# A change to a kernel

A Trainium2 kernel in raw Bass for eight cores. Each change is traced through the code before it is run; then its result is given, and at the end why.

## The inputs

From the reference program:

~~~python
D_MODEL = 1024
BATCH = 8
SEQ = 2048
DEPTH = 2
DEC_BATCH = 128
DEC_SEQ = 4
N_META = 16
D_MIX = D_MODEL
D_MLSTM = D_MIX // 2
D_LRU = D_MIX - D_MLSTM
MLSTM_HEADS = 4
MLSTM_HEAD_DIM = D_MLSTM // MLSTM_HEADS
LRU_BLOCKS = 8
LRU_BLOCK_DIM = D_LRU // LRU_BLOCKS
CONV_WIDTH = 4
LRU_C = 8.0
CHUNK = 64
D_FF = ((8 * D_MODEL // 3 + 127) // 128) * 128
EPS = 1e-6
SPLITS = [D_MLSTM, 2 * D_MLSTM, 3 * D_MLSTM, 4 * D_MLSTM, 4 * D_MLSTM + MLSTM_HEADS,
          4 * D_MLSTM + 2 * MLSTM_HEADS, 4 * D_MLSTM + 2 * MLSTM_HEADS + D_LRU]
D_IN = 4 * D_MLSTM + 2 * MLSTM_HEADS + 2 * D_LRU
def setup_inputs(seed: int = 0) -> dict:
    key = jax.random.key(seed)
    ks = jax.random.split(key, 40)
    f32 = jnp.float32
    def nrm(k, shape, scale):
        return jax.random.normal(k, shape, f32) * scale
    H, dh = MLSTM_HEADS, MLSTM_HEAD_DIM
    a_c = jax.random.uniform(ks[0], (DEPTH, D_LRU), f32, minval=0.9, maxval=0.999)
    s = a_c ** (1.0 / LRU_C)
    lru_lambda = jnp.log(s) - jnp.log1p(-s)
    b_gates = jnp.concatenate([nrm(ks[1], (DEPTH, H), 0.1),
                               3.0 + 3.0 * jax.random.uniform(ks[2], (DEPTH, H), f32)], axis=-1)
    return {
        'x_prompt': nrm(ks[3], (BATCH, SEQ, D_MODEL), 1.0),
        'x_sample': nrm(ks[4], (DEC_BATCH, DEC_SEQ, D_MODEL), 1.0),
        'state_mlstm_C': nrm(ks[5], (DEPTH, DEC_BATCH, H, dh, dh), 0.1),
        'state_mlstm_n': nrm(ks[6], (DEPTH, DEC_BATCH, H, dh), 0.5),
        'state_mlstm_m': nrm(ks[7], (DEPTH, DEC_BATCH, H), 1.0),
        'state_lru_h': nrm(ks[8], (DEPTH, DEC_BATCH, D_LRU), 0.5),
        'state_conv': nrm(ks[9], (DEPTH, DEC_BATCH, CONV_WIDTH - 1, D_LRU), 1.0),
        'meta_tokens': nrm(ks[10], (N_META, D_MODEL), 1.0),
        'g_ff1': 1.0 + nrm(ks[11], (DEPTH, D_MODEL), 0.02),
        'w_ff1_gate': nrm(ks[12], (DEPTH, D_MODEL, D_FF), D_MODEL ** -0.5),
        'w_ff1_up': nrm(ks[13], (DEPTH, D_MODEL, D_FF), D_MODEL ** -0.5),
        'w_ff1_down': nrm(ks[14], (DEPTH, D_FF, D_MODEL), D_FF ** -0.5),
        'g_mix': 1.0 + nrm(ks[15], (DEPTH, D_MODEL), 0.02),
        'w_in': nrm(ks[16], (DEPTH, D_MODEL, D_IN), D_MODEL ** -0.5),
        'b_gates': b_gates,
        'conv_w': nrm(ks[17], (DEPTH, CONV_WIDTH, D_LRU), CONV_WIDTH ** -0.5),
        'conv_b': nrm(ks[18], (DEPTH, D_LRU), 0.02),
        'w_rg_a': nrm(ks[19], (DEPTH, LRU_BLOCKS, LRU_BLOCK_DIM, LRU_BLOCK_DIM), LRU_BLOCK_DIM ** -0.5),
        'b_rg_a': nrm(ks[20], (DEPTH, D_LRU), 0.02),
        'w_rg_x': nrm(ks[21], (DEPTH, LRU_BLOCKS, LRU_BLOCK_DIM, LRU_BLOCK_DIM), LRU_BLOCK_DIM ** -0.5),
        'b_rg_x': nrm(ks[22], (DEPTH, D_LRU), 0.02),
        'lru_lambda': lru_lambda,
        'g_mlstm_out': 1.0 + nrm(ks[23], (DEPTH, D_MLSTM), 0.02),
        'g_lru_out': 1.0 + nrm(ks[24], (DEPTH, D_LRU), 0.02),
        'w_out': nrm(ks[25], (DEPTH, D_MIX, D_MODEL), D_MIX ** -0.5),
        'g_ff2': 1.0 + nrm(ks[26], (DEPTH, D_MODEL), 0.02),
        'w_ff2_gate': nrm(ks[27], (DEPTH, D_MODEL, D_FF), D_MODEL ** -0.5),
        'w_ff2_up': nrm(ks[28], (DEPTH, D_MODEL, D_FF), D_MODEL ** -0.5),
        'w_ff2_down': nrm(ks[29], (DEPTH, D_FF, D_MODEL), D_FF ** -0.5),
        'g_final': 1.0 + nrm(ks[30], (D_MODEL,), 0.02),
    }
~~~

## The kernel

This version passes the check below. Parts that the changes do not touch are left out, as marked.

~~~python
import numpy as np
import concourse.bass as bass
import concourse.mybir as mybir
from concourse.bass_utils import run_bass_kernel_spmd
F32 = mybir.dt.float32
BF16 = mybir.dt.bfloat16
AF = mybir.ActivationFunctionType
ALU = mybir.AluOpType
NCORES = 8
D = 1024
NKC = 8
SEQ = 2048
NMETA = 16
TP = NMETA + SEQ
NSQ = 16
NST = 4
NS = NSQ * NST
T = TP + NS
DFF = 2816
NJ = DFF // 128
NJP = NJ // 2
H = 4
DH = 128
DLRU = 512
DEPTH = 2
EPS = 1e-6
TILES = [(0, 512), (512, 512), (1024, 512), (1536, 512), (2048, 80)]
NTL = len(TILES)
CHUNKS = [(128 * c, 128) for c in range(16)] + [(2048, 16), (TP, NS)]
NCH = len(CHUNKS)
GROUPS = [[0, 1, 2], [3, 4, 5], [6, 7, 8], [9, 10]]
KSCALE = DH ** -0.5
def _vec_layout():
    off = {}
    n = 0
    for l in range(DEPTH):
        for nm, w in (("g_ff1", 8), ("g_mix", 8), ("g_ff2", 8), ("conv_w", 16), ("conv_b", 4),
                      ("b_rg_a", 4), ("b_rg_x", 4), ("lru_lambda", 4), ("g_lru_out", 4),
                      ("b_i", 1), ("b_f", 1)):
            off[(nm, l)] = n
            n += w
    off[("g_final", 0)] = n
    n += 8
    return off, n
VOFF, NV = _vec_layout()
# ... lines 46 to 48 left out
        self.done = sem
# ... lines 50 to 52 left out
    def tick(self, *label):
        self.n += 1
        if label:
            self.labels[label] = self.n
        return 1
    def note(self, *label):
        self.labels[label] = self.n
    def at(self, *label):
        return self.labels.get(label, 0)
    def wait_ge(self, sem, value):
        if value > self.passed.get(id(sem), 0):
            self.passed[id(sem)] = value
            self.e.wait_ge(sem, value)
class Slot:
    def __init__(self, sem):
        self.done = sem
        self.n = 0
    def tick(self):
        self.n += 1
        return 16
# ... lines 73 to 76 left out
def _emit(labels):
    nc = bass.Bass("TRN2", target_bir_lowering=False)
    I = lambda nm, shp: nc.dram_tensor(nm, list(shp), F32, kind="ExternalInput").ap()
    O = lambda nm, shp: nc.dram_tensor(nm, list(shp), F32, kind="ExternalOutput").ap()
    xT_d = I("xT", [128, NKC, T])
# ... lines 82 to 98 left out
    yT_d = O("yT", [128, NKC, T])
# ... lines 100 to 108 left out
    pe = Line(nc.tensor, nc.alloc_semaphore("pe_done"), labels["pe"])
    act = Line(nc.scalar, nc.alloc_semaphore("act_done"), labels["act"])
    dve = Line(nc.vector, nc.alloc_semaphore("dve_done"), labels["dve"])
    pool = Line(nc.gpsimd, nc.alloc_semaphore("pool_done"), labels["pool"])
    sp = Line(nc.sync, nc.alloc_semaphore("sp_done"), labels["sp"])
    slot = lambda nm: Slot(nc.alloc_semaphore(nm))
    d_vec, d_cf, d_gml = slot("d_vec"), slot("d_cf"), slot("d_gml")
    d_x = [slot(f"d_x{k}") for k in range(NKC)]
    d_y = [slot(f"d_y{k}") for k in range(NKC)]
    d_r8 = [slot(f"d_r8_{i}") for i in range(3)]
    d_r4 = [slot(f"d_r4_{i}") for i in range(3)]
    d_wg, d_wrg, d_m0, d_pm, d_om = slot("d_wg"), slot("d_wrg"), slot("d_m0"), slot("d_pm"), slot("d_om")
# ... lines 121 to 125 left out
    def SB(nm, shp, dt=F32):
        n = 1
        for s in shp[1:]:
            n *= s
        n *= 2 if dt == BF16 else 4
        t = nc.alloc_sbuf_tensor_at(nm, list(shp), dt, offset=top[0])
        top[0] += n + (-n) % 32
        return t
    ps = [nc.alloc_psum_tensor(f"ps{i}", [128, 512], F32) for i in range(8)]
    x = SB("x", [128, NKC, T])
    xn = SB("xn", [128, NKC, T], BF16)
# ... lines 137 to 140 left out
    R8 = [SB(f"r8_{i}", [128, NKC, 512], BF16) for i in range(3)]
    epsc = SB("epsc", [128, 1])
    ones_f4 = SB("ones_f4", [H, 128])
    stage0 = top[0]
    sq = SB("f_sq", [128, NKC, 512], BF16)
    rs = [SB("f_rs0", [128, 512]), SB("f_rs1", [128, 512])]
    hg = SB("f_h", [128, 6, T], BF16)
    sg = [SB("f_sg0", [128, 512]), SB("f_sg1", [128, 512])]
# ... lines 149 to 153 left out
    dcs = SB("m_dcs", [128, H, NSQ])
    dcsT = SB("m_dcsT", [NSQ, H])
    stage1 = top[0]
    msq = SB("r_sq", [128, NKC, 512], BF16)
    mrs = [SB("r_rs0", [128, 512]), SB("r_rs1", [128, 512])]
    top[0] = stage1
    wg = SB("r_wg", [128, NKC, 8], BF16)
    R1 = SB("r_R1", [H, T])
    R2 = SB("r_R2", [H, T])
    R3 = SB("r_R3", [H, T])
    nbf = SB("r_nbf", [H, 1])
# ... lines 165 to 171 left out
    NB = 5
# ... lines 173 to 218 left out
    ones_b = cb[:, 320:448]
# ... lines 220 to 222 left out
    def V(nm, l, j=0, n=1, rows=128):
        o = VOFF[(nm, l)] + j
        return vec[0:rows, o:o + n]
    def w_gu(l, f, jp):
        return l * 30 + f * 19 + jp
    def w_in(l, h):
        return l * 30 + 11 + h
# ... lines 230 to 233 left out
    def r8_has(i):
        return d_r8[i % 3].done, 16 * (i // 3 + 1)
    def w_dn(l, f, jp):
        return (l * 2 + f) * NJP + jp
    def r4_has(i):
        return d_r4[i % 3].done, 16 * (i // 3 + 1)
    def stage_end(q, *stage):
        q.note("end", *stage)
        for o in (pe, act, dve):
            if o.e is not q.e:
                q.wait_ge(o.done, o.at("end", *stage))
        l = stage[0]
        if stage[1] == "gates":
            q.wait_ge(d_pm.done, 16 * (l + 1))
            q.wait_ge(d_om.done, 16 * (l + 1))
        if stage[1] == "heads":
            q.wait_ge(d_pct.done, 16 * H * (l + 1))
            q.wait_ge(d_on.done, 16 * H * (l + 1))
            q.wait_ge(d_oc.done, 16 * H * (l + 1))
        if stage[1] == "out":
            q.wait_ge(d_oh.done, 16 * (l + 1))
            q.wait_ge(d_ph.done, 16 * (l + 1))
            q.wait_ge(d_pcv.done, 16 * 4 * (l + 1))
            q.wait_ge(d_ocv.done, 16 * 4 * (l + 1))
    def pe_norm(key):
        for ti, (c0, n) in enumerate(TILES):
            pe.wait_ge(act.done, act.at("sq", key, ti))
            q_ = msq if key[1] == "mix" else sq
            for kc in range(NKC):
                i = pe.e.matmul(ps[ti][:, 0:n], lhsT=ones_b, rhs=q_[:, kc, 0:n], start=(kc == 0), stop=(kc == NKC - 1))
            i.then_inc(pe.done, pe.tick("nmm", key, ti))
    def ffn_bank(g):
        return 5 + sum(20 * len(p) + 8 * NTL for p in GROUPS[:g])
    def pe_ffn(l, f):
        pe_norm((l, f))
        for g, pairs in enumerate(GROUPS):
            nj = 2 * len(pairs)
            U = nj * NTL
            b0 = ffn_bank(g)
            for pi, jp in enumerate(pairs):
                wt = R8[w_gu(l, f, jp) % 3]
                pe.wait_ge(*r8_has(w_gu(l, f, jp)))
                for jj in range(2):
                    for ti, (c0, n) in enumerate(TILES):
                        u = (2 * pi + jj) * NTL + ti
                        pg, pu = ps[(b0 + 2 * u) % 8], ps[(b0 + 2 * u + 1) % 8]
                        if g == 0 and u < NTL:
                            pe.wait_ge(dve.done, dve.at("xn", (l, f), ti))
                        if u >= 4:
                            pe.wait_ge(dve.done, dve.at("hg", l, f, g, u - 4))
                        elif g > 0:
                            pe.wait_ge(dve.done, dve.at("x+", l, f, g - 1, 33 + 2 * u))
                        else:
                            pe.wait_ge(act.done, act.at("nln", (l, f), u + 1))
                        for kc in range(NKC):
                            i = pe.e.matmul(pg[:, 0:n], lhsT=wt[:, kc, jj * 128:(jj + 1) * 128],
                                            rhs=xn[:, kc, c0:c0 + n], start=(kc == 0), stop=(kc == NKC - 1))
                        i.then_inc(pe.done, pe.tick("gate", l, f, g, u))
                        for kc in range(NKC):
                            i = pe.e.matmul(pu[:, 0:n], lhsT=wt[:, kc, 256 + jj * 128:256 + (jj + 1) * 128],
                                            rhs=xn[:, kc, c0:c0 + n], start=(kc == 0), stop=(kc == NKC - 1))
                        i.then_inc(pe.done, pe.tick("up", l, f, g, u))
                pe.note("used8", w_gu(l, f, jp))
            for jp in pairs:
                pe.wait_ge(*r4_has(w_dn(l, f, jp)))
            for ti, (c0, n) in enumerate(TILES):
                for m in range(NKC):
                    d = ti * NKC + m
                    pt = ps[(b0 + 2 * U + d) % 8]
                    pe.wait_ge(dve.done, dve.at("hg", l, f, g, U - 5 + ti))
                    if d >= 8:
                        pe.wait_ge(dve.done, dve.at("x+", l, f, g, d - 8))
                    else:
                        pe.wait_ge(dve.done, dve.at("hg", l, f, g, U - 4 + d // 2))
                    for jl in range(nj):
                        wt = R4[w_dn(l, f, pairs[jl // 2]) % 3]
                        i = pe.e.matmul(pt[:, 0:n], lhsT=wt[:, jl % 2, m * 128:(m + 1) * 128], rhs=hg[:, jl, c0:c0 + n],
                                        start=(jl == 0), stop=(jl == nj - 1))
                    i.then_inc(pe.done, pe.tick("down", l, f, g, d))
            for jp in pairs:
                pe.note("used4", w_dn(l, f, jp))
        stage_end(pe, l, f)
    def pe_gates(l):
        pe.wait_ge(d_wg.done, 16 * (l + 1))
        for ti, (c0, n) in enumerate(TILES):
            pi_, pf_ = ps[(5 + 2 * ti) % 8], ps[(6 + 2 * ti) % 8]
            pe.wait_ge(dve.done, dve.at("xn", (l, "mix"), ti))
            if ti == 4:
                pe.wait_ge(act.done, act.at("ef", l, 0))
            else:
                pe.wait_ge(act.done, act.at("nln", (l, "mix"), ti + 1))
            for kc in range(NKC):
                pe.e.matmul(pi_[0:H, 0:n], lhsT=wg[:, kc, 0:4], rhs=xn[:, kc, c0:c0 + n], start=(kc == 0), stop=(kc == NKC - 1))
            for kc in range(NKC):
                i = pe.e.matmul(pf_[0:H, 0:n], lhsT=wg[:, kc, 4:8], rhs=xn[:, kc, c0:c0 + n], start=(kc == 0),
                                stop=(kc == NKC - 1))
            i.then_inc(pe.done, pe.tick("if", l, ti))
        pe.wait_ge(act.done, act.at("rows", l))
        for ci, (c0, n) in enumerate(CHUNKS):
            if ci >= 6:
                pe.wait_ge(act.done, act.at("cols", l, ci - 6))
            for qi, Rt in enumerate((R2, R1, R3)):
                i = pe.e.transpose(ps[ci % 6][0:n, 4 * qi:4 * qi + 4], Rt[:, c0:c0 + n], ident_f[0:H, 0:H])
            i.then_inc(pe.done, pe.tick("colT", l, ci))
        pe.wait_ge(dve.done, dve.at("dce", l))
        pe.e.matmul(ps[6][:, 0:H * 33], lhsT=ones_f4[:], rhs=dce[:].rearrange("p h j -> p (h j)"), start=True,
                    stop=True).then_inc(pe.done, pe.tick("dcb", l))
        pe.e.transpose(ps[7][0:NSQ, 0:H], dcr[:, 17:33], ident_f[0:H, 0:H]).then_inc(pe.done, pe.tick("dcT", l))
        stage_end(pe, l, "gates")
    ITS = [(h, ci) for h in range(H) for ci in range(NCH)]
    NI = len(ITS)
# ... lines 345 to 458 left out
        for ti, (c0, n) in enumerate(TILES):
# ... lines 460 to 488 left out
    def pe_out(l):
        for i in range(2):
            wt = R8[w_out(l, i) % 3]
            pe.wait_ge(*r8_has(w_out(l, i)))
            for mo in range(4):
                for ti, (c0, n) in enumerate(TILES):
                    k_ = (4 * i + mo) * NTL + ti
                    if k_ >= 8:
                        pe.wait_ge(dve.done, dve.at("xo", l, k_ - 8))
                    for kc in range(NKC):
                        k = pe.e.matmul(ps[k_ % 8][:, 0:n], lhsT=wt[:, kc, mo * 128:(mo + 1) * 128],
                                        rhs=mixin[:, kc, c0:c0 + n], start=(kc == 0), stop=(kc == NKC - 1))
                    k.then_inc(pe.done, pe.tick("out", l, k_))
            pe.note("used8", w_out(l, i))
        stage_end(pe, l, "out")
    def pe_program():
        pe.wait_ge(dve.done, dve.at("const"))
        for l in range(DEPTH):
            pe_ffn(l, 0)
            pe_norm((l, "mix"))
            stage_end(pe, l, "mnorm")
            pe_gates(l)
            pe_heads(l)
            pe_lru(l)
            pe_out(l)
            pe_ffn(l, 1)
        pe_norm((DEPTH, "end"))
    def act_norm(key):
        q_, r_ = (msq, mrs) if key[1] == "mix" else (sq, rs)
        for ti, (c0, n) in enumerate(TILES):
            b = ti % 2
            if ti > 0:
                act.wait_ge(pe.done, pe.at("nmm", key, ti - 1))
            act.e.activation(out=q_[:, :, 0:n], in_=x[:, :, c0:c0 + n], func=AF.Square).then_inc(
                act.done, act.tick("sq", key, ti))
            act.wait_ge(pe.done, pe.at("nmm", key, ti))
            if ti >= 2:
                act.wait_ge(dve.done, dve.at("xn", key, ti - 2))
            act.e.activation(out=r_[b][:, 0:n], in_=ps[ti][:, 0:n], func=AF.Ln, scale=1.0 / D,
                             bias=epsc[:, 0:1]).then_inc(act.done, act.tick("nln", key, ti))
            act.wait_ge(act.done, act.n)
            act.e.activation(out=r_[b][:, 0:n], in_=r_[b][:, 0:n], func=AF.Exp, scale=-0.5).then_inc(
                act.done, act.tick("rs", key, ti))
    def act_ffn(l, f):
        act_norm((l, f))
        for g, pairs in enumerate(GROUPS):
            b0 = ffn_bank(g)
            for u in range(2 * len(pairs) * NTL):
                n = TILES[u % NTL][1]
                act.wait_ge(pe.done, pe.at("gate", l, f, g, u))
                if u >= 2:
                    act.wait_ge(dve.done, dve.at("hg", l, f, g, u - 2))
                elif g > 0:
                    act.wait_ge(dve.done, dve.at("hg", l, f, g - 1, 2 * len(GROUPS[g - 1]) * NTL - 2 + u))
                act.e.activation(out=sg[u % 2][:, 0:n], in_=ps[(b0 + 2 * u) % 8][:, 0:n], func=AF.Silu).then_inc(
                    act.done, act.tick("sg", l, f, g, u))
        stage_end(act, l, f)
    def act_gates(l):
        act.e.mul(out=nbf[:], in_=V("b_f", l, rows=H), mul=-1.0).then_inc(act.done, act.tick())
        act.wait_ge(act.done, act.n)
        for ti, (c0, n) in enumerate(TILES):
            act.wait_ge(pe.done, pe.at("if", l, ti))
            act.e.activation(out=R1[:, c0:c0 + n], in_=ps[(5 + 2 * ti) % 8][0:H, 0:n], func=AF.Identity,
                             bias=V("b_i", l, rows=H), scale=1.0).then_inc(act.done, act.tick("ri", l, ti))
            act.e.activation(out=R2[:, c0:c0 + n], in_=ps[(6 + 2 * ti) % 8][0:H, 0:n], func=AF.Exp, bias=nbf[:],
                             scale=-1.0).then_inc(act.done, act.tick("ef", l, ti))
        act.wait_ge(act.done, act.n)
        act.e.activation(out=R2[:], in_=R2[:], func=AF.Ln, bias=1.0, scale=1.0).then_inc(act.done, act.tick("sp", l))
        act.wait_ge(dve.done, dve.at("dcr", l))
        act.e.activation(out=dcr[:], in_=dcr[:], func=AF.Exp).then_inc(act.done, act.tick("dcr", l))
        act.wait_ge(dve.done, dve.at("R2", l))
        act.e.activation(out=R2[:], in_=R2[:], func=AF.Exp).then_inc(act.done, act.tick("R2", l))
        act.wait_ge(dve.done, dve.at("R3", l))
        act.e.activation(out=R3[:], in_=R3[:], func=AF.Exp).then_inc(act.done, act.tick("R3", l))
        act.wait_ge(dve.done, dve.at("R1", l))
        act.e.activation(out=R1[:], in_=R1[:], func=AF.Exp).then_inc(act.done, act.tick("rows", l))
        for ci, (c0, n) in enumerate(CHUNKS):
            act.wait_ge(pe.done, pe.at("colT", l, ci))
            act.e.activation(out=cols[0:n, ci, :], in_=ps[ci % 6][0:n, 0:12], func=AF.Copy).then_inc(
                act.done, act.tick("cols", l, ci))
        act.wait_ge(pe.done, pe.at("dcb", l))
        ptv = ps[6][:, 0:H * 33].rearrange("p (h j) -> p h j", j=33)
        act.e.activation(out=dcp[:], in_=ptv[:, :, 0:17], func=AF.Copy).then_inc(act.done, act.tick())
        act.e.activation(out=dcs[:], in_=ptv[:, :, 17:33], func=AF.Copy).then_inc(act.done, act.tick())
        act.wait_ge(pe.done, pe.at("dcT", l))
        act.e.activation(out=dcsT[:], in_=ps[7][0:NSQ, 0:H], func=AF.Copy).then_inc(act.done, act.tick())
        stage_end(act, l, "gates")
        act.wait_ge(act.done, act.n)
# ... lines 577 to 654 left out
    def act_lru(l):
# ... lines 656 to 667 left out
        for ti, (c0, n) in enumerate(TILES):
            npr = min(n, TP - c0)
            for cc in range(4):
# ... lines 671 to 731 left out
                act.wait_ge(dve.done, dve.at("gel", l, ti, cc))
                act.e.activation(out=tmp[:, 0:n], in_=tmp[:, 0:n], func=AF.Exp, scale=-1.5957691216057308).then_inc(
                    act.done, act.tick())
                act.wait_ge(act.done, act.n)
                act.e.activation(out=tmp[:, 0:n], in_=tmp[:, 0:n], func=AF.Ln, bias=1.0, scale=1.0).then_inc(
                    act.done, act.tick())
                act.wait_ge(act.done, act.n)
                act.e.activation(out=tmp[:, 0:n], in_=tmp[:, 0:n], func=AF.Exp, scale=-1.0).then_inc(
                    act.done, act.tick("sig", l, ti, cc))
            act.wait_ge(pe.done, pe.at("hss", l, ti))
            if ti > 0:
                act.wait_ge(dve.done, dve.at("yl", l, ti - 1))
            act.e.activation(out=rsl[:, 0:n], in_=ps[2][:, 0:n], func=AF.Ln, scale=1.0 / DLRU, bias=epsc[:, 0:1]).then_inc(
                act.done, act.tick())
            act.wait_ge(act.done, act.n)
            act.e.activation(out=rsl[:, 0:n], in_=rsl[:, 0:n], func=AF.Exp, scale=-0.5).then_inc(
                act.done, act.tick("rsl", l, ti))
        stage_end(act, l, "lru")
    def act_program():
        act.wait_ge(d_vec.done, 16)
        for k in range(NKC):
            act.wait_ge(d_x[k].done, 16)
        act.wait_ge(dve.done, dve.at("const"))
        for l in range(DEPTH):
            act_ffn(l, 0)
            act_norm((l, "mix"))
            stage_end(act, l, "mnorm")
            act_gates(l)
            act_heads(l)
            act_lru(l)
            stage_end(act, l, "out")
            act_ffn(l, 1)
        act_norm((DEPTH, "end"))
    def dve_norm(key, g, out):
        r_ = mrs if key[1] == "mix" else rs
        for ti, (c0, n) in enumerate(TILES):
            dve.wait_ge(act.done, act.at("rs", key, ti))
            for kc in range(NKC):
                dve.e.scalar_tensor_tensor(out=out[:, kc, c0:c0 + n], in0=x[:, kc, c0:c0 + n], scalar=g[:, kc:kc + 1],
                                           in1=r_[ti % 2][:, 0:n], op0=ALU.mult, op1=ALU.mult).then_inc(
                    dve.done, dve.tick("xn", key, ti))
    def dve_ffn(l, f):
        dve_norm((l, f), V("g_ff1" if f == 0 else "g_ff2", l, 0, 8), xn)
        for g, pairs in enumerate(GROUPS):
            nj = 2 * len(pairs)
            U = nj * NTL
            b0 = ffn_bank(g)
            for u in range(U):
                jl, ti = u // NTL, u % NTL
                c0, n = TILES[ti]
                dve.wait_ge(act.done, act.at("sg", l, f, g, u))
                dve.wait_ge(pe.done, pe.at("up", l, f, g, u))
                if g > 0:
                    dve.wait_ge(pe.done, pe.at("down", l, f, g - 1, ti * NKC + NKC - 1))
                dve.e.tensor_tensor(out=hg[:, jl, c0:c0 + n], in0=sg[u % 2][:, 0:n], in1=ps[(b0 + 2 * u + 1) % 8][:, 0:n],
                                    op=ALU.mult).then_inc(dve.done, dve.tick("hg", l, f, g, u))
            for d in range(NTL * NKC):
                ti, m = d // NKC, d % NKC
                c0, n = TILES[ti]
                dve.wait_ge(pe.done, pe.at("down", l, f, g, d))
                if g > 0:
                    dve.wait_ge(dve.done, dve.at("x+", l, f, g - 1, d))
                dve.e.scalar_tensor_tensor(out=x[:, m, c0:c0 + n], in0=ps[(b0 + 2 * U + d) % 8][:, 0:n], scalar=0.5,
                                           in1=x[:, m, c0:c0 + n], op0=ALU.mult, op1=ALU.add).then_inc(
                    dve.done, dve.tick("x+", l, f, g, d))
        stage_end(dve, l, f)
        dve.wait_ge(dve.done, dve.n)
    def dve_gates(l):
        v = dve.e
        dve.wait_ge(act.done, act.at("sp", l))
        v.tensor_tensor_scan(out=R3[:, 0:TP], data0=R2[:, 0:TP], data1=R2[:, 0:TP], initial=0.0, op0=ALU.add,
                             op1=ALU.max).then_inc(dve.done, dve.tick())
        v.tensor_copy(out=R3[:, TP:TP + 16], in_=R2[:, TP:TP + 16]).then_inc(dve.done, dve.tick())
        for t in range(1, NST):
            dve.wait_ge(dve.done, dve.n)
            v.tensor_tensor(out=R3[:, TP + 16 * t:TP + 16 * t + 16], in0=R3[:, TP + 16 * (t - 1):TP + 16 * t],
                            in1=R2[:, TP + 16 * t:TP + 16 * t + 16], op=ALU.add).then_inc(dve.done, dve.tick())
        dve.wait_ge(dve.done, dve.n)
        v.tensor_tensor(out=R1[:], in0=R1[:], in1=R3[:], op=ALU.add).then_inc(dve.done, dve.tick())
        dve.wait_ge(dve.done, dve.n)
        v.tensor_tensor_scan(out=R2[:, 0:TP], data0=R1[:, 0:TP], data1=R1[:, 0:TP], initial=0.0, op0=ALU.max,
                             op1=ALU.max).then_inc(dve.done, dve.tick())
        dve.wait_ge(d_m0.done, 16 * (l + 1))
        v.tensor_tensor(out=R2[:, TP:TP + 16], in0=R1[:, TP:TP + 16], in1=m0[:], op=ALU.max).then_inc(dve.done, dve.tick())
        for t in range(1, NST):
            dve.wait_ge(dve.done, dve.n)
            v.tensor_tensor(out=R2[:, TP + 16 * t:TP + 16 * t + 16], in0=R2[:, TP + 16 * (t - 1):TP + 16 * t],
                            in1=R1[:, TP + 16 * t:TP + 16 * t + 16], op=ALU.max).then_inc(dve.done, dve.tick())
        v.memset(mref[:, 0:1], 0.0).then_inc(dve.done, dve.tick())
        dve.wait_ge(dve.done, dve.n)
# ... lines 822 to 977 left out
        for ti, (c0, n) in enumerate(TILES):
# ... lines 979 to 1042 left out
    def dve_out(l):
        for i in range(2):
            for mo in range(4):
                m = 4 * i + mo
                for ti, (c0, n) in enumerate(TILES):
                    k_ = m * NTL + ti
                    dve.wait_ge(pe.done, pe.at("out", l, k_))
                    dve.e.tensor_tensor(out=x[:, m, c0:c0 + n], in0=ps[k_ % 8][:, 0:n], in1=x[:, m, c0:c0 + n],
                                        op=ALU.add).then_inc(dve.done, dve.tick("xo", l, k_))
        stage_end(dve, l, "out")
        dve.wait_ge(dve.done, dve.n)
    def dve_program():
# ... lines 1055 to 1059 left out
        v.memset(cb[:, 320:448], 1.0).then_inc(dve.done, dve.tick())
        v.memset(epsc[:], EPS).then_inc(dve.done, dve.tick())
        v.memset(ones_f4[:], 1.0).then_inc(dve.done, dve.tick("const"))
        dve.wait_ge(dve.done, dve.n)
        for k in range(NKC):
            dve.wait_ge(d_x[k].done, 16)
        for l in range(DEPTH):
            dve_ffn(l, 0)
            dve_norm((l, "mix"), V("g_mix", l, 0, 8), xn)
            stage_end(dve, l, "mnorm")
            dve_gates(l)
            dve_heads(l)
            dve_lru(l)
            dve_out(l)
            dve_ffn(l, 1)
        dve_norm((DEPTH, "end"), V("g_final", 0, 0, 8), x)
    def pool_r8(i, src):
        if i >= 3:
            pool.wait_ge(pe.done, pe.at("used8", i - 3))
        pool.e.dma_start(out=R8[i % 3][:], in_=src).then_inc(d_r8[i % 3].done, d_r8[i % 3].tick())
    def pool_item(i):
        if i >= DEPTH * 30:
# ... lines 1082 to 1098 left out
        for jp in range(NJP):
# ... lines 1100 to 1107 left out
    def pool_program():
        pool_item(0)
        pool_item(1)
        for l in range(DEPTH):
            pool_ffn(l, 0)
            pool_item(w_in(l, 2))
            stage_end(pool, l, "mnorm")
            pool.e.dma_start(out=wg[:], in_=wgt_d[l]).then_inc(d_wg.done, d_wg.tick())
            stage_end(pool, l, "gates")
            for h in range(H):
                pool_ct0(l, h)
                if h > 0:
                    pool_item(w_in(l, h) + 2)
            stage_end(pool, l, "heads")
            pool.e.dma_start(out=wrg[:], in_=wrg_d[l]).then_inc(d_wrg.done, d_wrg.tick())
            pool_item(w_out(l, 0))
            pool_item(w_out(l, 1))
            pool_item(w_gu(l, 1, 0))
            pool_item(w_gu(l, 1, 1))
            pool_item(w_gu(l, 1, 2))
            pool_ffn(l, 1)
            pool_item(w_gu(l + 1, 0, 2))
# ... lines 1130 to 1134 left out
        sp.e.dma_start(out=C0[:], in_=sC_d[l, h]).then_inc(d_c0.done, d_c0.tick())
        if h > 0:
            sp.wait_ge(dve.done, dve.at("CT0n", l, h - 1))
        sp.e.dma_start(out=n0T[:], in_=snT_d[l, h]).then_inc(d_n0t.done, d_n0t.tick())
        sp.e.dma_start(out=n0[:], in_=sn_d[l, h]).then_inc(d_n0.done, d_n0.tick())
    def sp_program():
        sp.e.dma_start(out=vec[:], in_=vec_d).then_inc(d_vec.done, d_vec.tick())
        sp.e.dma_start(out=cf[:], in_=cf_d).then_inc(d_cf.done, d_cf.tick())
        sp.e.dma_start(out=gml[:], in_=gml_d).then_inc(d_gml.done, d_gml.tick())
        for k in range(NKC):
            sp.e.dma_start(out=x[:, k, :], in_=xT_d[:, k, :]).then_inc(d_x[k].done, d_x[k].tick())
        for l in range(DEPTH):
            stage_end(sp, l, "mnorm")
            sp.e.dma_start(out=m0[:], in_=sm_d[l]).then_inc(d_m0.done, d_m0.tick())
# ... lines 1149 to 1171 left out
            sp.wait_ge(act.done, act.at("hso", l, 3))
            sp.e.dma_start(out=oh_d[l], in_=hs_o[:]).then_inc(d_oh.done, d_oh.tick())
            sp.e.dma_start(out=ph_d[l], in_=php[:]).then_inc(d_ph.done, d_ph.tick())
        sp.wait_ge(dve.done, dve.at("xn", (DEPTH, "end"), NTL - 1))
        for k in range(NKC):
            sp.e.dma_start(out=yT_d[:, k, :], in_=x[:, k, :]).then_inc(d_y[k].done, d_y[k].tick())
        for s in (d_pm, d_om, d_oh, d_ph):
            sp.wait_ge(s.done, 16 * DEPTH)
        for s in (d_pct, d_on, d_oc, d_pcv, d_ocv):
            sp.wait_ge(s.done, 16 * DEPTH * 4)
        for k in range(NKC):
            sp.wait_ge(d_y[k].done, 16)
    sp_program()
    pool_program()
    pe_program()
# ... lines 1187 to 1248 left out
def _prep_core(c, A):
    sl = slice(NSQ * c, NSQ * (c + 1))
    X = np.concatenate([A["meta_tokens"], A["x_prompt"][c],
# ... lines 1252 to 1254 left out
    C = A["state_mlstm_C"][:, sl]
# ... lines 1256 to 1264 left out
_NC_CACHE = {}
def kernel(**inputs):
    A = {k: np.asarray(v, dtype=np.float32) for k, v in inputs.items()}
# ... lines 1268 to 1277 left out
    R = res.results
    B = NCORES
# ... lines 1280 to 1291 left out
    for c in range(B):
        r = R[c]
        sl = slice(NSQ * c, NSQ * (c + 1))
        Y = r["yT"].transpose(1, 0, 2).reshape(D, T).T
# ... lines 1296 to 1310 left out
~~~

## The check

Each version is built for the chip and then run in the instruction-level simulator with its race detector on. The run must end, and the outputs must be finite and agree with the reference within bounds. A version can fail by a data race, a semaphore race, a deadlock, NaN or inf, wrong values, a read of memory that it has not written, or a refusal by the build. The simulator fills memory that was never written with NaN and refuses most reads of bytes that still belong to an earlier tile. The race detector takes semaphore waits and drains, with what follows from them, as order. Queue order serves between TensorE's matmuls and transposes, except in the row-tile case below; on another engine it does not order a compute instruction's write after an earlier compute instruction's read, whatever the distance. It also counts as data races, when nothing orders them, two engines on one PSUM bank and 32-partition quadrant, reads included; two matmuls from different row tiles of one tiling mode into one bank and quadrant; and two Pool instructions in which different Q7 cores both read or both write the same 16 partitions, the cores being counted from each operand's start partition. A wait on an engine's compute instruction covers its earlier compute instructions. Most reads of SBUF or PSUM bytes last written under another tensor's name are refused, padding included.

## Change 1, to the kernel above

~~~diff
--- before.py
+++ after.py
@@ -28,7 +28,8 @@
 NTL = len(TILES)
 CHUNKS = [(128 * c, 128) for c in range(16)] + [(2048, 16), (TP, NS)]
 NCH = len(CHUNKS)
-GROUPS = [[0, 1, 2], [3, 4, 5], [6, 7, 8], [9, 10]]
+GROUPS = [[0, 1], [2, 3, 4], [5, 6, 7], [8, 9, 10]]
+LASTG = len(GROUPS) - 1
 KSCALE = DH ** -0.5
 def _vec_layout():
     off = {}
@@ -113,8 +114,8 @@
     sp = Line(nc.sync, nc.alloc_semaphore("sp_done"), labels["sp"])
     slot = lambda nm: Slot(nc.alloc_semaphore(nm))
     d_vec, d_cf, d_gml = slot("d_vec"), slot("d_cf"), slot("d_gml")
-    d_x = [slot(f"d_x{k}") for k in range(NKC)]
-    d_y = [slot(f"d_y{k}") for k in range(NKC)]
+    d_x = [slot(f"d_x{t}") for t in range(NTL)]
+    d_y = [slot(f"d_y{t}") for t in range(NTL)]
     d_r8 = [slot(f"d_r8_{i}") for i in range(3)]
     d_r4 = [slot(f"d_r4_{i}") for i in range(3)]
     d_wg, d_wrg, d_m0, d_pm, d_om = slot("d_wg"), slot("d_wrg"), slot("d_m0"), slot("d_pm"), slot("d_om")
@@ -142,7 +143,6 @@
     epsc = SB("epsc", [128, 1])
     ones_f4 = SB("ones_f4", [H, 128])
     stage0 = top[0]
-    sq = SB("f_sq", [128, NKC, 512], BF16)
     rs = [SB("f_rs0", [128, 512]), SB("f_rs1", [128, 512])]
     hg = SB("f_h", [128, 6, T], BF16)
     sg = [SB("f_sg0", [128, 512]), SB("f_sg1", [128, 512])]
@@ -154,8 +154,6 @@
     dcs = SB("m_dcs", [128, H, NSQ])
     dcsT = SB("m_dcsT", [NSQ, H])
     stage1 = top[0]
-    msq = SB("r_sq", [128, NKC, 512], BF16)
-    mrs = [SB("r_rs0", [128, 512]), SB("r_rs1", [128, 512])]
     top[0] = stage1
     wg = SB("r_wg", [128, NKC, 8], BF16)
     R1 = SB("r_R1", [H, T])
@@ -255,73 +253,96 @@
             q.wait_ge(d_ph.done, 16 * (l + 1))
             q.wait_ge(d_pcv.done, 16 * 4 * (l + 1))
             q.wait_ge(d_ocv.done, 16 * 4 * (l + 1))
-    def pe_norm(key):
-        for ti, (c0, n) in enumerate(TILES):
-            pe.wait_ge(act.done, act.at("sq", key, ti))
-            q_ = msq if key[1] == "mix" else sq
-            for kc in range(NKC):
-                i = pe.e.matmul(ps[ti][:, 0:n], lhsT=ones_b, rhs=q_[:, kc, 0:n], start=(kc == 0), stop=(kc == NKC - 1))
-            i.then_inc(pe.done, pe.tick("nmm", key, ti))
-    def ffn_bank(g):
-        return 5 + sum(20 * len(p) + 8 * NTL for p in GROUPS[:g])
+    def pe_norm(key, ti):
+        c0, n = TILES[ti]
+        pe.wait_ge(act.done, act.at("sq", key, ti))
+        for kc in range(NKC):
+            i = pe.e.matmul(ps[7][:, 0:n], lhsT=ones_b, rhs=xn[:, kc, c0:c0 + n], start=(kc == 0), stop=(kc == NKC - 1))
+        i.then_inc(pe.done, pe.tick("nmm", key, ti))
+    def before(l, f):
+        return (l, 0) if f == 1 else (l - 1, 1)
+    def key_after(l, f):
+        return (l, "mix") if f == 0 else ((l + 1, 0) if l + 1 < DEPTH else (DEPTH, "end"))
+    def leads(l, f):
+        return f == 1 or l == 0
+    FFN_TURNS = sum(20 * len(p) + 8 * NTL for p in GROUPS)
+    def ffn_base(l, f, g):
+        first = 0 if leads(l, f) else FFN_TURNS
+        return first + sum(20 * len(p) + 8 * NTL for p in GROUPS[:g])
+    def ffn_freed(l, f, k):
+        k -= 7
+        if k < 0:
+            return dve.done, dve.at("const")
+        if k < ffn_base(l, f, 0):
+            l, f = l - 1, 1
+        g = max(g_ for g_ in range(len(GROUPS)) if ffn_base(l, f, g_) <= k)
+        k -= ffn_base(l, f, g)
+        U = 2 * len(GROUPS[g]) * NTL
+        if k >= 2 * U:
+            return dve.done, dve.at("x+", l, f, g, k - 2 * U)
+        if k % 2 == 1:
+            return dve.done, dve.at("hg", l, f, g, k // 2)
+        return act.done, act.at("sg", l, f, g, k // 2)
     def pe_ffn(l, f):
-        pe_norm((l, f))
+        if leads(l, f):
+            pe_norm((l, f), 0)
         for g, pairs in enumerate(GROUPS):
             nj = 2 * len(pairs)
             U = nj * NTL
-            b0 = ffn_bank(g)
-            for pi, jp in enumerate(pairs):
-                wt = R8[w_gu(l, f, jp) % 3]
-                pe.wait_ge(*r8_has(w_gu(l, f, jp)))
-                for jj in range(2):
-                    for ti, (c0, n) in enumerate(TILES):
-                        u = (2 * pi + jj) * NTL + ti
-                        pg, pu = ps[(b0 + 2 * u) % 8], ps[(b0 + 2 * u + 1) % 8]
-                        if g == 0 and u < NTL:
-                            pe.wait_ge(dve.done, dve.at("xn", (l, f), ti))
-                        if u >= 4:
-                            pe.wait_ge(dve.done, dve.at("hg", l, f, g, u - 4))
-                        elif g > 0:
-                            pe.wait_ge(dve.done, dve.at("x+", l, f, g - 1, 33 + 2 * u))
-                        else:
-                            pe.wait_ge(act.done, act.at("nln", (l, f), u + 1))
-                        for kc in range(NKC):
-                            i = pe.e.matmul(pg[:, 0:n], lhsT=wt[:, kc, jj * 128:(jj + 1) * 128],
-                                            rhs=xn[:, kc, c0:c0 + n], start=(kc == 0), stop=(kc == NKC - 1))
-                        i.then_inc(pe.done, pe.tick("gate", l, f, g, u))
-                        for kc in range(NKC):
-                            i = pe.e.matmul(pu[:, 0:n], lhsT=wt[:, kc, 256 + jj * 128:256 + (jj + 1) * 128],
-                                            rhs=xn[:, kc, c0:c0 + n], start=(kc == 0), stop=(kc == NKC - 1))
-                        i.then_inc(pe.done, pe.tick("up", l, f, g, u))
-                pe.note("used8", w_gu(l, f, jp))
+            b0 = ffn_base(l, f, g)
+            for ti, (c0, n) in enumerate(TILES):
+                for jl in range(nj):
+                    jp, jj = pairs[jl // 2], jl % 2
+                    u = ti * nj + jl
+                    wt = R8[w_gu(l, f, jp) % 3]
+                    pg, pu = ps[(b0 + 2 * u) % 7], ps[(b0 + 2 * u + 1) % 7]
+                    if ti == 0:
+                        pe.wait_ge(*r8_has(w_gu(l, f, jp)))
+                    if g == 0 and jl == 0:
+                        pe.wait_ge(dve.done, dve.at("xn", (l, f), ti))
+                    pe.wait_ge(*ffn_freed(l, f, b0 + 2 * u))
+                    for kc in range(NKC):
+                        i = pe.e.matmul(pg[:, 0:n], lhsT=wt[:, kc, jj * 128:(jj + 1) * 128],
+                                        rhs=xn[:, kc, c0:c0 + n], start=(kc == 0), stop=(kc == NKC - 1))
+                    i.then_inc(pe.done, pe.tick("gate", l, f, g, u))
+                    pe.wait_ge(*ffn_freed(l, f, b0 + 2 * u + 1))
+                    for kc in range(NKC):
+                        i = pe.e.matmul(pu[:, 0:n], lhsT=wt[:, kc, 256 + jj * 128:256 + (jj + 1) * 128],
+                                        rhs=xn[:, kc, c0:c0 + n], start=(kc == 0), stop=(kc == NKC - 1))
+                    i.then_inc(pe.done, pe.tick("up", l, f, g, u))
+                    if ti == NTL - 1 and jj == 1:
+                        pe.note("used8", w_gu(l, f, jp))
+                    if g == 0 and leads(l, f) and jl == 1 and ti + 1 < NTL:
+                        pe_norm((l, f), ti + 1)
+                    if g == 0 and not leads(l, f) and ti == 0:
+                        pe_norm((l, f), 3 + jl) if jl < 2 else None
             for jp in pairs:
                 pe.wait_ge(*r4_has(w_dn(l, f, jp)))
             for ti, (c0, n) in enumerate(TILES):
+                pe.wait_ge(dve.done, dve.at("hg", l, f, g, ti * nj + nj - 1))
                 for m in range(NKC):
                     d = ti * NKC + m
-                    pt = ps[(b0 + 2 * U + d) % 8]
-                    pe.wait_ge(dve.done, dve.at("hg", l, f, g, U - 5 + ti))
-                    if d >= 8:
-                        pe.wait_ge(dve.done, dve.at("x+", l, f, g, d - 8))
-                    else:
-                        pe.wait_ge(dve.done, dve.at("hg", l, f, g, U - 4 + d // 2))
+                    pt = ps[(b0 + 2 * U + d) % 7]
+                    pe.wait_ge(*ffn_freed(l, f, b0 + 2 * U + d))
                     for jl in range(nj):
                         wt = R4[w_dn(l, f, pairs[jl // 2]) % 3]
                         i = pe.e.matmul(pt[:, 0:n], lhsT=wt[:, jl % 2, m * 128:(m + 1) * 128], rhs=hg[:, jl, c0:c0 + n],
                                         start=(jl == 0), stop=(jl == nj - 1))
                     i.then_inc(pe.done, pe.tick("down", l, f, g, d))
+                    if g == LASTG and m == 4 and 1 <= ti <= 3:
+                        pe_norm(key_after(l, f), ti - 1)
             for jp in pairs:
                 pe.note("used4", w_dn(l, f, jp))
-        stage_end(pe, l, f)
+        if key_after(l, f)[1] != 0:
+            pe_norm(key_after(l, f), 3)
+            pe_norm(key_after(l, f), 4)
     def pe_gates(l):
         pe.wait_ge(d_wg.done, 16 * (l + 1))
         for ti, (c0, n) in enumerate(TILES):
-            pi_, pf_ = ps[(5 + 2 * ti) % 8], ps[(6 + 2 * ti) % 8]
+            pi_, pf_ = ps[2 * (ti % 3)], ps[2 * (ti % 3) + 1]
             pe.wait_ge(dve.done, dve.at("xn", (l, "mix"), ti))
-            if ti == 4:
-                pe.wait_ge(act.done, act.at("ef", l, 0))
-            else:
-                pe.wait_ge(act.done, act.at("nln", (l, "mix"), ti + 1))
+            if ti >= 3:
+                pe.wait_ge(act.done, act.at("ef", l, ti - 3))
             for kc in range(NKC):
                 pe.e.matmul(pi_[0:H, 0:n], lhsT=wg[:, kc, 0:4], rhs=xn[:, kc, c0:c0 + n], start=(kc == 0), stop=(kc == NKC - 1))
             for kc in range(NKC):
@@ -505,52 +526,73 @@
         pe.wait_ge(dve.done, dve.at("const"))
         for l in range(DEPTH):
             pe_ffn(l, 0)
-            pe_norm((l, "mix"))
             stage_end(pe, l, "mnorm")
             pe_gates(l)
             pe_heads(l)
             pe_lru(l)
             pe_out(l)
             pe_ffn(l, 1)
-        pe_norm((DEPTH, "end"))
-    def act_norm(key):
-        q_, r_ = (msq, mrs) if key[1] == "mix" else (sq, rs)
-        for ti, (c0, n) in enumerate(TILES):
-            b = ti % 2
-            if ti > 0:
-                act.wait_ge(pe.done, pe.at("nmm", key, ti - 1))
-            act.e.activation(out=q_[:, :, 0:n], in_=x[:, :, c0:c0 + n], func=AF.Square).then_inc(
-                act.done, act.tick("sq", key, ti))
-            act.wait_ge(pe.done, pe.at("nmm", key, ti))
-            if ti >= 2:
-                act.wait_ge(dve.done, dve.at("xn", key, ti - 2))
-            act.e.activation(out=r_[b][:, 0:n], in_=ps[ti][:, 0:n], func=AF.Ln, scale=1.0 / D,
-                             bias=epsc[:, 0:1]).then_inc(act.done, act.tick("nln", key, ti))
-            act.wait_ge(act.done, act.n)
-            act.e.activation(out=r_[b][:, 0:n], in_=r_[b][:, 0:n], func=AF.Exp, scale=-0.5).then_inc(
-                act.done, act.tick("rs", key, ti))
+    def norm_before(key):
+        l, f = key
+        return (l, 0) if f == "mix" else ((l, "mix") if f == 1 else (l - 1, 1))
+    def act_square(key, ti):
+        c0, n = TILES[ti]
+        if key[1] == 1:
+            act.wait_ge(dve.done, dve.at("end", key[0], "out"))
+        elif key == (0, 0):
+            act.wait_ge(d_x[ti].done, 16)
+        else:
+            l, f = (key[0], 0) if key[1] == "mix" else (key[0] - 1, 1)
+            act.wait_ge(dve.done, dve.at("x+", l, f, LASTG, ti * NKC + NKC - 1))
+        act.e.activation(out=xn[:, :, c0:c0 + n], in_=x[:, :, c0:c0 + n], func=AF.Square).then_inc(
+            act.done, act.tick("sq", key, ti))
+    def act_root(key, ti):
+        c0, n = TILES[ti]
+        b = ti % 2
+        act.wait_ge(pe.done, pe.at("nmm", key, ti))
+        if ti >= 2:
+            act.wait_ge(dve.done, dve.at("xn", key, ti - 2))
+        elif key != (0, 0):
+            act.wait_ge(dve.done, dve.at("xn", norm_before(key), NTL - 1 - b))
+        act.e.activation(out=rs[b][:, 0:n], in_=ps[7][:, 0:n], func=AF.Ln, scale=1.0 / D,
+                         bias=epsc[:, 0:1]).then_inc(act.done, act.tick("nln", key, ti))
+        act.wait_ge(act.done, act.n)
+        act.e.activation(out=rs[b][:, 0:n], in_=rs[b][:, 0:n], func=AF.Exp, scale=-0.5).then_inc(
+            act.done, act.tick("rs", key, ti))
     def act_ffn(l, f):
-        act_norm((l, f))
+        if leads(l, f):
+            act_square((l, f), 0)
+            act_root((l, f), 0)
         for g, pairs in enumerate(GROUPS):
-            b0 = ffn_bank(g)
-            for u in range(2 * len(pairs) * NTL):
-                n = TILES[u % NTL][1]
-                act.wait_ge(pe.done, pe.at("gate", l, f, g, u))
-                if u >= 2:
-                    act.wait_ge(dve.done, dve.at("hg", l, f, g, u - 2))
-                elif g > 0:
-                    act.wait_ge(dve.done, dve.at("hg", l, f, g - 1, 2 * len(GROUPS[g - 1]) * NTL - 2 + u))
-                act.e.activation(out=sg[u % 2][:, 0:n], in_=ps[(b0 + 2 * u) % 8][:, 0:n], func=AF.Silu).then_inc(
-                    act.done, act.tick("sg", l, f, g, u))
-        stage_end(act, l, f)
+            nj = 2 * len(pairs)
+            b0 = ffn_base(l, f, g)
+            for ti, (c0, n) in enumerate(TILES):
+                for jl in range(nj):
+                    u = ti * nj + jl
+                    if g == 0 and leads(l, f) and ti + 1 < NTL and jl == 0:
+                        act_square((l, f), ti + 1)
+                    act.wait_ge(pe.done, pe.at("gate", l, f, g, u))
+                    if u >= 2:
+                        act.wait_ge(dve.done, dve.at("hg", l, f, g, u - 2))
+                    elif g > 0:
+                        act.wait_ge(dve.done, dve.at("hg", l, f, g - 1, 2 * len(GROUPS[g - 1]) * NTL - 2 + u))
+                    elif (l, f) != (0, 0):
+                        act.wait_ge(dve.done, dve.at("hg", *before(l, f), LASTG, 2 * len(GROUPS[LASTG]) * NTL - 2 + u))
+                    act.e.activation(out=sg[u % 2][:, 0:n], in_=ps[(b0 + 2 * u) % 7][:, 0:n], func=AF.Silu).then_inc(
+                        act.done, act.tick("sg", l, f, g, u))
+                    if g == 0 and leads(l, f) and ti + 1 < NTL and jl == 2:
+                        act_root((l, f), ti + 1)
+        for ti in range(NTL):
+            act_square(key_after(l, f), ti)
+            act_root(key_after(l, f), ti)
     def act_gates(l):
         act.e.mul(out=nbf[:], in_=V("b_f", l, rows=H), mul=-1.0).then_inc(act.done, act.tick())
         act.wait_ge(act.done, act.n)
         for ti, (c0, n) in enumerate(TILES):
             act.wait_ge(pe.done, pe.at("if", l, ti))
-            act.e.activation(out=R1[:, c0:c0 + n], in_=ps[(5 + 2 * ti) % 8][0:H, 0:n], func=AF.Identity,
+            act.e.activation(out=R1[:, c0:c0 + n], in_=ps[2 * (ti % 3)][0:H, 0:n], func=AF.Identity,
                              bias=V("b_i", l, rows=H), scale=1.0).then_inc(act.done, act.tick("ri", l, ti))
-            act.e.activation(out=R2[:, c0:c0 + n], in_=ps[(6 + 2 * ti) % 8][0:H, 0:n], func=AF.Exp, bias=nbf[:],
+            act.e.activation(out=R2[:, c0:c0 + n], in_=ps[2 * (ti % 3) + 1][0:H, 0:n], func=AF.Exp, bias=nbf[:],
                              scale=-1.0).then_inc(act.done, act.tick("ef", l, ti))
         act.wait_ge(act.done, act.n)
         act.e.activation(out=R2[:], in_=R2[:], func=AF.Ln, bias=1.0, scale=1.0).then_inc(act.done, act.tick("sp", l))
@@ -749,53 +791,61 @@
         stage_end(act, l, "lru")
     def act_program():
         act.wait_ge(d_vec.done, 16)
-        for k in range(NKC):
-            act.wait_ge(d_x[k].done, 16)
         act.wait_ge(dve.done, dve.at("const"))
         for l in range(DEPTH):
             act_ffn(l, 0)
-            act_norm((l, "mix"))
             stage_end(act, l, "mnorm")
             act_gates(l)
             act_heads(l)
             act_lru(l)
             stage_end(act, l, "out")
             act_ffn(l, 1)
-        act_norm((DEPTH, "end"))
-    def dve_norm(key, g, out):
-        r_ = mrs if key[1] == "mix" else rs
-        for ti, (c0, n) in enumerate(TILES):
-            dve.wait_ge(act.done, act.at("rs", key, ti))
+    def dve_norm(key, ti, kc):
+        c0, n = TILES[ti]
+        l, f = key
+        g = V("g_final", 0, kc) if f == "end" else V("g_mix" if f == "mix" else ("g_ff1" if f == 0 else "g_ff2"), l, kc)
+        dve.wait_ge(act.done, act.at("rs", key, ti))
+        dve.e.scalar_tensor_tensor(out=(x if f == "end" else xn)[:, kc, c0:c0 + n], in0=x[:, kc, c0:c0 + n], scalar=g,
+                                   in1=rs[ti % 2][:, 0:n], op0=ALU.mult, op1=ALU.mult).then_inc(
+            dve.done, dve.tick("xn", key, ti))
+    def dve_ffn(l, f):
+        if leads(l, f):
             for kc in range(NKC):
-                dve.e.scalar_tensor_tensor(out=out[:, kc, c0:c0 + n], in0=x[:, kc, c0:c0 + n], scalar=g[:, kc:kc + 1],
-                                           in1=r_[ti % 2][:, 0:n], op0=ALU.mult, op1=ALU.mult).then_inc(
-                    dve.done, dve.tick("xn", key, ti))
-    def dve_ffn(l, f):
-        dve_norm((l, f), V("g_ff1" if f == 0 else "g_ff2", l, 0, 8), xn)
+                dve_norm((l, f), 0, kc)
         for g, pairs in enumerate(GROUPS):
             nj = 2 * len(pairs)
             U = nj * NTL
-            b0 = ffn_bank(g)
-            for u in range(U):
-                jl, ti = u // NTL, u % NTL
-                c0, n = TILES[ti]
-                dve.wait_ge(act.done, act.at("sg", l, f, g, u))
-                dve.wait_ge(pe.done, pe.at("up", l, f, g, u))
-                if g > 0:
-                    dve.wait_ge(pe.done, pe.at("down", l, f, g - 1, ti * NKC + NKC - 1))
-                dve.e.tensor_tensor(out=hg[:, jl, c0:c0 + n], in0=sg[u % 2][:, 0:n], in1=ps[(b0 + 2 * u + 1) % 8][:, 0:n],
-                                    op=ALU.mult).then_inc(dve.done, dve.tick("hg", l, f, g, u))
-            for d in range(NTL * NKC):
-                ti, m = d // NKC, d % NKC
-                c0, n = TILES[ti]
-                dve.wait_ge(pe.done, pe.at("down", l, f, g, d))
-                if g > 0:
-                    dve.wait_ge(dve.done, dve.at("x+", l, f, g - 1, d))
-                dve.e.scalar_tensor_tensor(out=x[:, m, c0:c0 + n], in0=ps[(b0 + 2 * U + d) % 8][:, 0:n], scalar=0.5,
-                                           in1=x[:, m, c0:c0 + n], op0=ALU.mult, op1=ALU.add).then_inc(
-                    dve.done, dve.tick("x+", l, f, g, d))
-        stage_end(dve, l, f)
+            b0 = ffn_base(l, f, g)
+            for ti, (c0, n) in enumerate(TILES):
+                for jl in range(nj):
+                    u = ti * nj + jl
+                    dve.wait_ge(act.done, act.at("sg", l, f, g, u))
+                    dve.wait_ge(pe.done, pe.at("up", l, f, g, u))
+                    if g > 0:
+                        dve.wait_ge(pe.done, pe.at("down", l, f, g - 1, ti * NKC + NKC - 1))
+                    elif (l, f) != (0, 0):
+                        dve.wait_ge(pe.done, pe.at("down", *before(l, f), LASTG, ti * NKC + NKC - 1))
+                    dve.e.tensor_tensor(out=hg[:, jl, c0:c0 + n], in0=sg[u % 2][:, 0:n],
+                                        in1=ps[(b0 + 2 * u + 1) % 7][:, 0:n], op=ALU.mult).then_inc(
+                        dve.done, dve.tick("hg", l, f, g, u))
+                    if g == 0 and leads(l, f) and ti + 1 < NTL and jl >= 2:
+                        for kc in range(NKC // 2 * (jl - 2), NKC // 2 * (jl - 1)):
+                            dve_norm((l, f), ti + 1, kc)
+            for ti, (c0, n) in enumerate(TILES):
+                for m in range(NKC):
+                    d = ti * NKC + m
+                    dve.wait_ge(pe.done, pe.at("down", l, f, g, d))
+                    if g > 0:
+                        dve.wait_ge(dve.done, dve.at("x+", l, f, g - 1, d))
+                    dve.e.scalar_tensor_tensor(out=x[:, m, c0:c0 + n], in0=ps[(b0 + 2 * U + d) % 7][:, 0:n], scalar=0.5,
+                                               in1=x[:, m, c0:c0 + n], op0=ALU.mult, op1=ALU.add).then_inc(
+                        dve.done, dve.tick("x+", l, f, g, d))
+                    if g == LASTG and ti >= 2:
+                        dve_norm(key_after(l, f), ti - 2, m)
         dve.wait_ge(dve.done, dve.n)
+        for ti in (3, 4):
+            for kc in range(NKC):
+                dve_norm(key_after(l, f), ti, kc)
     def dve_gates(l):
         v = dve.e
         dve.wait_ge(act.done, act.at("sp", l))
@@ -1061,18 +1111,14 @@
         v.memset(epsc[:], EPS).then_inc(dve.done, dve.tick())
         v.memset(ones_f4[:], 1.0).then_inc(dve.done, dve.tick("const"))
         dve.wait_ge(dve.done, dve.n)
-        for k in range(NKC):
-            dve.wait_ge(d_x[k].done, 16)
         for l in range(DEPTH):
             dve_ffn(l, 0)
-            dve_norm((l, "mix"), V("g_mix", l, 0, 8), xn)
             stage_end(dve, l, "mnorm")
             dve_gates(l)
             dve_heads(l)
             dve_lru(l)
             dve_out(l)
             dve_ffn(l, 1)
-        dve_norm((DEPTH, "end"), V("g_final", 0, 0, 8), x)
     def pool_r8(i, src):
         if i >= 3:
             pool.wait_ge(pe.done, pe.at("used8", i - 3))
@@ -1141,8 +1187,8 @@
         sp.e.dma_start(out=vec[:], in_=vec_d).then_inc(d_vec.done, d_vec.tick())
         sp.e.dma_start(out=cf[:], in_=cf_d).then_inc(d_cf.done, d_cf.tick())
         sp.e.dma_start(out=gml[:], in_=gml_d).then_inc(d_gml.done, d_gml.tick())
-        for k in range(NKC):
-            sp.e.dma_start(out=x[:, k, :], in_=xT_d[:, k, :]).then_inc(d_x[k].done, d_x[k].tick())
+        for ti, (c0, n) in enumerate(TILES):
+            sp.e.dma_start(out=x[:, :, c0:c0 + n], in_=xT_d[:, :, c0:c0 + n]).then_inc(d_x[ti].done, d_x[ti].tick())
         for l in range(DEPTH):
             stage_end(sp, l, "mnorm")
             sp.e.dma_start(out=m0[:], in_=sm_d[l]).then_inc(d_m0.done, d_m0.tick())
@@ -1172,15 +1218,15 @@
             sp.wait_ge(act.done, act.at("hso", l, 3))
             sp.e.dma_start(out=oh_d[l], in_=hs_o[:]).then_inc(d_oh.done, d_oh.tick())
             sp.e.dma_start(out=ph_d[l], in_=php[:]).then_inc(d_ph.done, d_ph.tick())
-        sp.wait_ge(dve.done, dve.at("xn", (DEPTH, "end"), NTL - 1))
-        for k in range(NKC):
-            sp.e.dma_start(out=yT_d[:, k, :], in_=x[:, k, :]).then_inc(d_y[k].done, d_y[k].tick())
+        for ti, (c0, n) in enumerate(TILES):
+            sp.wait_ge(dve.done, dve.at("xn", (DEPTH, "end"), ti))
+            sp.e.dma_start(out=yT_d[:, :, c0:c0 + n], in_=x[:, :, c0:c0 + n]).then_inc(d_y[ti].done, d_y[ti].tick())
         for s in (d_pm, d_om, d_oh, d_ph):
             sp.wait_ge(s.done, 16 * DEPTH)
         for s in (d_pct, d_on, d_oc, d_pcv, d_ocv):
             sp.wait_ge(s.done, 16 * DEPTH * 4)
-        for k in range(NKC):
-            sp.wait_ge(d_y[k].done, 16)
+        for ti in range(NTL):
+            sp.wait_ge(d_y[ti].done, 16)
     sp_program()
     pool_program()
     pe_program()
~~~

### Trace

1. The diff in order.
   - `GROUPS` becomes 2,3,3,3 pairs and `LASTG` is 3.
   - `d_x`, `d_y` become five slots, one per tile.
   - `sq`, `msq`, `mrs` go; squares go to `xn`, and mix roots go to `rs`.
   - `pe_norm` handles one tile and uses bank 7 only.
   - The FFN ring is seven banks through `ffn_base`/`ffn_freed`, tile-outer.
   - Next norms run inside the last group's down phase; `stage_end(.., l, f)` goes.
   - `pe_gates`/`act_gates` use banks 0 to 5.
   - `act_square`, `act_root`, `dve_norm` are per tile; the `d_x` waits move.
   - `sp` loads and stores by tile.

2. Names and space. Three buffers go and none is added, so space does not grow. `V(nm, l, kc)` gives `[128,1]`, and g_final uses row key 0. `act_square` writes bf16 `xn` from fp32 `x`, both SBUF. The matmul reads `xn` under the name the square wrote, and `rs[b][:, 0:n]` is written at the same n (80 on the last tile) that the DVE reads.

3. Ring arithmetic. `FFN_TURNS` = 20·11 + 160 = 380. Group bases are 0, 80, 180, 280, and group 0 spans 2U = 40 plus 40 downs = 80, which agrees. Turn k uses bank k%7, and the freeing turn k-7 has the same bank. Turn 7 gives k=0, so gate 0, read by ACT: label sg 0. Turn 8 gives hg 0. A first down in group 0, turn 40, gives k=33, odd: hg 16. Turn 80 gives k=73, d=33: `x+`. For (1,0), turn 380 gives 373 < 380, so (0,1), g=3, 373-280-60 = 33: `x+` 33. Turn 387 gives 380, (1,0) sg 0. Each label is the bank's actual reader.

4. Do the first seven turns of a leading FFN lack a bank wait? For (0,0) no one used the banks. For (l,1), PE ended `pe_out` with `stage_end(pe, l, "out")`, which waits for `dve.at("end", l, "out")`, after the last `xo` read. Closed.

5. Bank 7. Does nmm ti overwrite what `nln` ti-1 still reads? `pe_norm` waits for sq ti. In ACT's emission sq ti follows root ti-1: leading, root(ti+1) at jl==2 and square(ti+2) at the next tile's jl==0; in the tail, square and root alternate. A wait on an engine's compute instruction covers its earlier compute instructions, so it is ordered. The ring is mod 7 and never reaches bank 7. Gates' `dcT` write to bank 7 lies behind `stage_end(pe, l, "mnorm")`, after ACT's last `nln`.

6. Gates. Tiles 0,1,2 use banks 0/1, 2/3, 4/5; tile 3 returns to 0/1 and waits ef 0, after ri 0; tile 4 waits ef 1. Earlier FFN readers ended before "mnorm". The transposes wait for "rows", after every ef. ACT reads the same indices `2 * (ti % 3)`.

7. `xn` as the square buffer. Tail: square(ti) waits `x+` of LASTG at ti·8+7; that follows a down, and all gate and up reads of `xn` precede downs on PE. Then nmm reads, root waits nmm, and `dve_norm` waits rs before overwriting. The next gate waits `xn`. Leading (l,1): `act_square` waits DVE's "out" end, which follows every `pe_out` matmul and hence the mixer reads of `xn`. For (0,0) it waits `d_x[ti]`.

8. DVE no longer waits `d_x`. Does it read `x` before the load? `dve_norm` waits rs, behind sq, behind `d_x[ti]`. `x+` of tile ti waits a down that waits hg ti·nj+nj-1, later in DVE order than the norm of tile ti, because leading norms are emitted in the previous tile's loop. The write after DVE's own read of `x` is thus ordered through PE, not by queue order.

9. `rs` reuse. root ti≥2 waits `xn` ti-2. For ti=0,1 it waits `xn(norm_before, 4)` and `(…, 3)`; tile 4 used rs[0] and tile 3 rs[1], so parity matches. `norm_before` maps mix→(l,0), 1→mix, (1,0)→(0,1), end→(1,1). Correct.

10. `rs`, `hg`, `sg` share space with mixer buffers, by the stage offsets (the reset lines are left out). Mix roots now stand in `rs`. The first printed mixer users, `wg`, `m0` and `nbf`, follow `stage_end(.., "mnorm")` of Pool, SP and ACT, each waiting DVE's end, after the last norm. `dve_gates` first waits "sp", behind ACT's stage end, which waits DVE's norms. Going back, ACT's "out" stage end waits PE, DVE and the DMA slots. The missing (l,f) stage end separates FFN from norm, whose buffers step 7 and step 9 order, and `(0,1)` also from `(1,0)`, whose ring and whose `sg` and `hg` step 3 and step 11 order.

11. `sg` and `hg` across FFNs. U is 20 or 30, even, so U-2+u keeps parity; `before` gives the preceding FFN. `hg` waits down of the previous group's tile. Group 0 writes four columns; columns 4 and 5 are rewritten in group 1 after group 0's downs, later on PE than the last FFN's. Closed.

12. Deadlock, leading case. ACT: sq0, root0, sq1, sg0, sg1, sg2 (needs hg0), root1 (needs nmm1, emitted after up 1). DVE: hg2, then half of norm 1 (needs rs1), hg3, the other half. PE u=3 needs sg0, and u=4 needs xn 1, hg0, sg1. u=6 needs hg2 and sg3. Nothing points forward. Middle tile 2: root3 waits xn 1, already done.

13. Deadlock, tail. nmm0 at d=12 needs sq0, `x+` 7. DVE at d=16 needs rs0. nmm1 at d=20 needs `x+` 15; nmm2 at d=28 needs `x+` 23; DVE at d=32 needs rs2, while PE's d=32 needs only `x+` 25. For mix and end, nmm3 and nmm4 follow the downs and need `x+` 31 and 39. For (0,1)→(1,0), nmm3 follows up 0 of (1,0), whose turns need `x+` 33, 34 and xn 0; nmm4 follows u=1, needing `x+` 35, 36. ACT's roots 3 and 4 then complete; DVE's norms 3 and 4 follow; PE's u=3 needs sg0, which ACT issues after root4. Closes.

14. Weights. All pairs of a group stay resident: at most three R8 slots and three R4 slots. "used8" is noted after the last tile's up. Item 4 needs used8 1 (group 0); item 5 needs used8 2, behind gates of 2,3,4 only, not their downs. `pool_ffn` and `pool_item` are partly left out; whether R8 or R4 is issued first in a turn, with a look-ahead of two or three items, this order has no cycle.

15. SP. Each tile store waits the last norm tick of its tile (the label is overwritten through kc=7), and `x` is not written again. Tile loads move 1024 runs, far under the 65,535 descriptors per engine which the Trainium skill's DMA page sets as the limit.

16. Weighing. No fault was found. The riskiest new access is the square write into `xn` beside live gate reads, closed by `act.wait_ge(dve.done, dve.at("x+", l, f, LASTG, ti * NKC + NKC - 1))`. The remaining doubt is in the omitted lines. The forecast is a pass.

Verdict before the run: it passes the check (chance of passing: 86 in 100).

### Result

The version passed the check. It also gave the right result on a Trainium2 chip.

## Why change 1 passed

A near version failed with a data race:

~~~text
PsumBankConflict: PSUM bank conflict (core 0): PE WRITE(ps0) and the earlier DVE READ(ps0) both use PSUM bank 0, partitions 0-31, and nothing orders them: the earlier instruction is DVE instruction #1960 and engine PE is only synchronized with DVE instructions through #1950.
[cut]
~~~

From that version to this one:

~~~diff
--- before.py
+++ after.py
@@ -266,14 +266,16 @@
     def leads(l, f):
         return f == 1 or l == 0
-    def ffn_base(g):
-        return sum(20 * len(p) + 8 * NTL for p in GROUPS[:g])
+    FFN_TURNS = sum(20 * len(p) + 8 * NTL for p in GROUPS)
+    def ffn_base(l, f, g):
+        first = 0 if leads(l, f) else FFN_TURNS
+        return first + sum(20 * len(p) + 8 * NTL for p in GROUPS[:g])
     def ffn_freed(l, f, k):
         k -= 7
         if k < 0:
-            if f == 1 or l == 0:
-                return dve.done, dve.at("const")
-            l, f, k = l - 1, 1, k + ffn_base(len(GROUPS))
-        g = max(g_ for g_ in range(len(GROUPS)) if ffn_base(g_) <= k)
-        k -= ffn_base(g)
+            return dve.done, dve.at("const")
+        if k < ffn_base(l, f, 0):
+            l, f = l - 1, 1
+        g = max(g_ for g_ in range(len(GROUPS)) if ffn_base(l, f, g_) <= k)
+        k -= ffn_base(l, f, g)
         U = 2 * len(GROUPS[g]) * NTL
         if k >= 2 * U:
@@ -288,5 +290,5 @@
             nj = 2 * len(pairs)
             U = nj * NTL
-            b0 = ffn_base(g)
+            b0 = ffn_base(l, f, g)
             for ti, (c0, n) in enumerate(TILES):
                 for jl in range(nj):
@@ -564,5 +566,5 @@
         for g, pairs in enumerate(GROUPS):
             nj = 2 * len(pairs)
-            b0 = ffn_base(g)
+            b0 = ffn_base(l, f, g)
             for ti, (c0, n) in enumerate(TILES):
                 for jl in range(nj):
@@ -583,6 +585,5 @@
         for ti in range(NTL):
             act_square(key_after(l, f), ti)
-            if key_after(l, f)[1] != 0 or ti < 3:
-                act_root(key_after(l, f), ti)
+            act_root(key_after(l, f), ti)
     def act_gates(l):
         act.e.mul(out=nbf[:], in_=V("b_f", l, rows=H), mul=-1.0).then_inc(act.done, act.tick())
@@ -815,5 +816,5 @@
             nj = 2 * len(pairs)
             U = nj * NTL
-            b0 = ffn_base(g)
+            b0 = ffn_base(l, f, g)
             for ti, (c0, n) in enumerate(TILES):
                 for jl in range(nj):
@@ -844,7 +845,6 @@
         dve.wait_ge(dve.done, dve.n)
         for ti in (3, 4):
-            if key_after(l, f)[1] != 0:
-                for kc in range(NKC):
-                    dve_norm(key_after(l, f), ti, kc)
+            for kc in range(NKC):
+                dve_norm(key_after(l, f), ti, kc)
     def dve_gates(l):
         v = dve.e
~~~

The place most likely to break is the handover from `(0,1)` to `(1,0)`, where no stage end separates the two FFNs and the PSUM ring must carry on. One FFN uses 380 turns, and 380 % 7 = 2, so a ring restarted at zero would put turn 0 of `(1,0)` in bank 0, while the preceding FFN's last seven turns, 373 to 379, end with turn 378 in bank 0 and 379 in bank 1.

The near version did that: `ffn_base(g)` restarted at 0, yet `k + ffn_base(len(GROUPS))` looked up turn 373. That is `x+` 33, the reader of bank 2. Bank 0's last reader is turn 378, `x+` 38, which DVE issues later. The message fits: a PE write of `ps0` against a DVE read of `ps0`, ordered only through an earlier DVE instruction; in that tail one norm follows each `x+`, so `x+` 33 and `x+` 38 stand ten DVE instructions apart, as #1950 and #1960 do. The diff also restores `act_root` and `dve_norm` for tiles 3 and 4 of `(1,0)`, which the near version skipped there and issued nowhere else in the printed code; the printed part of the message does not report that second fault.

Here `first = 0 if leads(l, f) else FFN_TURNS` starts `(1,0)` at 380, bank 2, and `ffn_freed` returns `x+` 33 for that same bank. The rule that two engines on one bank and quadrant need an order comes from the check and the PSUM page.

The trace in hindsight. The forecast was right. Step 3 decided it: turn 380 and turn 373 share bank 2, and the label `x+` 33 is that bank's reader. Step 13 also followed the `(0,1)` to `(1,0)` handover.

Step 15's 1024 runs are the rows of all five tile loads' common shape `[128, NKC, n]`, 128·8 = 1024 per load. Step 13's claim that `nmm3` and `nmm4` follow the downs for mix and end is borne out by the code. Step 2's three buffers are three names; `mrs` is a pair, so four tensors go, which leaves its conclusion as it is.

Step 14 rested on the partly omitted `pool_ffn` and `pool_item`, and step 10 on omitted stage offsets; the pass settles both doubts for this version, on the chip too.

To carry over. When a PSUM ring runs on across two stages without a barrier, check that the turns of one stage modulo the bank count carry into the next stage's base, so that the freeing turn looked up names the same bank's last reader.
